# A change to a kernel

A Trainium2 kernel in raw Bass. Each change is traced through the code before it is run; then its result is given, and at the end why.

## The inputs

From the reference program:

~~~python
D_MODEL = 1024
BATCH = 1
SEQ = 256
DEPTH = 2
N_MIXERS = 2
N_A_LAYERS = (DEPTH + 1) // 2
N_B_LAYERS = DEPTH // 2
GLA_HEADS = 4
GLA_DK = (D_MODEL // 2) // GLA_HEADS
GLA_DV = D_MODEL // GLA_HEADS
GLA_GATE_RANK = 16
GLA_GATE_NORM = 16.0
GLA_CHUNK = 64
GLA_QK = GLA_HEADS * GLA_DK
GLA_V = GLA_HEADS * GLA_DV
GLA_IN = 2 * GLA_QK + 2 * GLA_V + 2 * GLA_GATE_RANK
DIFF_HEADS = 8
DIFF_DH = D_MODEL // DIFF_HEADS // 2
DIFF_QK = DIFF_HEADS * 2 * DIFF_DH
DIFF_V = DIFF_HEADS * 2 * DIFF_DH
DIFF_IN = 2 * DIFF_QK + DIFF_V
Q_BLOCK = 128
REL_BUCKETS = 32
REL_MAX_DIST = 128
D_FF = 2816
EPS = 1e-6
DEPTH_2 = 1
CTX_LEN = 256
GRID_W = 64
ATT_HEADS = 8
ATT_KV_HEADS = 2
ATT_GROUP = ATT_HEADS // ATT_KV_HEADS
ATT_HEAD_DIM = 64
WINDOW = 128
ATT_BLOCK = 128
ROPE_BASE = 10000.0
ROPE_AXIS_DIM = ATT_HEAD_DIM // 2
ML_HEADS = 4
ML_V_DIM = 128
ML_QK_DIM = 64
ML_CHUNK = 64
ML_CONV = 3
ATT_WIDTH = ATT_HEADS * ATT_HEAD_DIM
ATT_KV_WIDTH = ATT_KV_HEADS * ATT_HEAD_DIM
def setup_inputs(seed=0):
    out = dict(first_inputs(seed))
    for name, value in second_inputs(seed + 1).items():
        if name != "x":
            out[name + "_2"] = value
    return out
def setup_inputs(seed=0):
    import zlib
    import numpy as np
    out = dict(_drawn_inputs(seed))
    spreads = {}
    factors = {'gla_o_norm_g': 4.17,
     'diff_qk_norm_g': 4.176,
     'diff_subln_g': 6.499,
     'g_pre_mix_2': 5.955,
     'attn_sink_2': 8.0,
     'g_mlstm_out_2': 36.857,
     'g_post_mix_2': 18.347,
     'g_pre_ffn_2': 10.892,
     'g_post_ffn_2': 19.326}
    for name, (base, spread) in spreads.items():
        noise = np.random.default_rng([zlib.crc32(name.encode()), seed]).standard_normal(out[name].shape)
        drawn = base * np.exp(spread * noise) if base else spread * noise
        out[name] = __import__('jax').numpy.asarray(drawn.astype(out[name].dtype))
    for name, factor in factors.items():
        out[name] = (out[name] * factor).astype(out[name].dtype)
    return out
~~~

## The kernel

This version passes the check below. Parts that the changes do not touch are left out, as marked.

~~~python
from contextlib import ExitStack
import numpy as np
import concourse.bass as bass
from concourse import mybir
F32 = mybir.dt.float32
F32R = mybir.dt.float32r
U8 = mybir.dt.uint8
ALU = mybir.AluOpType
ACT = mybir.ActivationFunctionType
AX = mybir.AxisListType
P = 128
S = 256
# ... lines 13 to 23 left out
DH, DDH = 8, 64
# ... lines 25 to 41 left out
def build_blocks(nc, A, C, out, stages=ALL_STAGES, scratch=None):
# ... lines 43 to 52 left out
    with ctx:
        def sb(name, shape, dt=F32):
            return ctx.enter_context(nc.sbuf_tensor(name, shape, dt))
        sems = {}
        def sem(name):
            if name not in sems:
                sems[name] = ctx.enter_context(nc.semaphore(name))
            return sems[name]
# ... lines 61 to 70 left out
        ident = sb("ident", [P, P])
# ... lines 72 to 83 left out
        arena = sb("arena", [P, arena_cols])
# ... lines 85 to 97 left out
        bank = [ctx.enter_context(nc.psum_tensor(f"bank{n}", [P, 512], F32)) for n in range(4)]
# ... lines 99 to 135 left out
        def transposed_columns(pe, u, outs, tok, n_tok, h_wait=None, col0=0):
            pe.wait_ge(sem("unit_split"), u + 1)
            hi, lo = as_columns(w_hi, u), as_columns(w_lo, u)
            for ct, o in enumerate(outs):
                c = slice(col0 + ct * P, col0 + (ct + 1) * P)
                for k in range(KT):
                    if h_wait is not None and ct == 0:
# ... lines 143 to 147 left out
        def natural_columns(pe, u, outs, tok, h_wait=None, n_cols=UC):
            pe.wait_ge(sem("unit_split"), u + 1)
            hi, lo = as_columns(w_hi, u), as_columns(w_lo, u)
            for t, o in enumerate(outs):
                r = slice(tok + t * P, tok + (t + 1) * P)
                for k in range(KT):
                    if h_wait is not None and t == 0:
# ... lines 155 to 162 left out
                for half in range(2):
                    c = slice(half * 512, half * 512 + 512)
                    for k in range(2):
                        a = left(k)
                        r = slice(t * P, (t + 1) * P)
                        mm = product(pe, acc[:, t, c], (a[0][:, r], a[1][:, r]), (hi[:, k, c], lo[:, k, c]),
                                     first and k == 0, last and k == 1)
                    if last and (t, half) != (TT - 1, 1):
                        mm.then_inc(sem("quarter_summed"), 1)
            mm.then_inc(sem("unit_used"), 1)
        def x_wait(eng, name, t):
            k = index[name]
            if k == 0:
                eng.wait_ge(sem("x_loaded"), 16)
            else:
                eng.wait_ge(sem("x_updated"), 2 * (k - 1) + t + 1)
        def norm_gain(name):
            i, j = {"ffn0": (0, 0), "gla": (0, 1), "ffn1": (0, 2), "ffn2": (1, 0), "diff": (1, 1),
                    "ffn3": (1, 2)}[name]
            at = COL_NORM + (i * 3 + j) * KT
            return lambda k: cols[:, at + k:at + k + 1]
        def norms_before(name):
            return sum(2 if n == "mix" else 1 for n in stages[:index[name]])
        def h_ready_before(name):
            return sum({"gla": 16, "diff": 16, "mix": 24}.get(n, 8) for n in stages[:index[name]])
        def norm_place(k):
            return bank[k // 2][:, (k % 2) * S:(k % 2 + 1) * S]
        def norm_vector(dve, n, h0, tok, g, mod=None, x=None, c0=0, unit=None):
            for t in range(TT):
                if t == 1 and unit is not None:
                    split_lo(dve, unit)
                dve.wait_ge(sem("norm_rstd"), 2 * n + t + 1)
                dve.tensor_scalar(xn[:, t, :], x[:, t, :], rstd[:, c0 + t:c0 + t + 1], None, ALU.mult)\
                    .then_inc(sem("norm_scaled"), 1)
            def low(k):
                dve.wait_ge(sem("h_hi_ready"), h0 + k + 1)
                dve.tensor_tensor(h_lo[:, k, tok:tok + S], h_full[:, k, :], h_hi[:, k, tok:tok + S].bitcast(F32),
                                  ALU.subtract).then_inc(sem("h_ready"), 1)
            for k in range(KT):
                flat = norm_place(k)
                if mod is None:
                    if k % 2 == 0:
                        dve.wait_ge(sem("h_hi_ready"), h0 + k + 2)
                    dve.scalar_tensor_tensor(h_lo[:, k, tok:tok + S], flat, g(k),
                                             h_hi[:, k, tok:tok + S].bitcast(F32), ALU.mult,
                                             ALU.subtract).then_inc(sem("h_ready"), 1)
                else:
                    if k % 2 == 0:
                        dve.wait_ge(sem("norm_transposed"), 4 * n + k // 2 + 1)
                    dve.tensor_scalar(h_full[:, k, :], flat, mod[:, 0, k:k + 1], mod[:, 1, k:k + 1], ALU.mult,
                                      ALU.add).then_inc(sem("h_full_ready"), 1)
                    if k >= 2:
                        low(k - 2)
            if mod is not None:
                low(KT - 2)
                low(KT - 1)
        def norm_squares(eng, x, name=None, c0=0):
            for t in range(TT):
                if name is not None:
                    x_wait(eng, name, t)
                eng.activation(xn[:, t, :], x[:, t, :], ACT.Square, accum_out=ssq[:, c0 + t:c0 + t + 1])\
                    .then_inc(sem("norm_squares"), 1)
        def norm_scalar(eng, n, h0, tok, g, mod=None):
            m = mods_before(n)
            for k in range(KT):
                if mod is None:
                    if k % 2 == 0:
                        eng.wait_ge(sem("norm_transposed"), 4 * n + k // 2 + 1)
                    eng.activation(h_hi[:, k, tok:tok + S], norm_place(k), ACT.Copy, scale=g(k))\
                        .then_inc(sem("h_hi_ready"), 1)
                else:
                    eng.wait_ge(sem("h_full_ready"), m * KT + k + 1)
                    eng.activation(h_hi[:, k, tok:tok + S], h_full[:, k, :], ACT.Copy)\
                        .then_inc(sem("h_hi_ready"), 1)
        def norm_pool(pool, n, c0=0):
            for t in range(TT):
                c, done = slice(c0 + t, c0 + t + 1), 2 * n + t + 1
                pool.wait_ge(sem("norm_squares"), done)
                pool.tensor_scalar(mean_sq[:, c], ssq[:, c], 1.0 / D, EPS, ALU.mult, ALU.add)\
                    .then_inc(sem("norm_mean"), 1)
# ... lines 243 to 252 stand in the diff
                for k in range(KT):
                    last = pe.transpose(norm_place(k)[:, t * P:(t + 1) * P], xn[:, t, k * P:(k + 1) * P],
                                        ident[:, :])
                    if t == TT - 1 and k % 2:
                        last.then_inc(sem("norm_transposed"), 1)
        h_full = region(2 * D, KT, S)
        def mods_before(n):
            return max(0, n - norms_before("mix")) if with_ada else 0
        GATE, UP, DOWN = bank[0], bank[1], acc
        def ffn_weights(name):
            f = FFN_STAGES[name]
            if f < 4:
                wgu, wd = A["ffn_w_gu"][f // 2, f % 2], A["ffn_w_down"][f // 2, f % 2]
            else:
                wgu, wd = A["w_ffn_in_2"][0], A["w_ffn_out_2"][0]
            v = wgu.rearrange("(k p) c -> p k c", p=P)
            d = wd.rearrange("(n k p) c -> p n k c", p=P, k=2)
            return v, d
        def ada_block(name, i):
            if with_ada and name in ADA_STAGES and 1 <= i <= KT:
                return ADA_STAGES.index(name)
            return None
        def ada_last(name, i):
            return with_ada and name in ADA_STAGES and i == KT + 1
        def ffn_unit(name, i, what):
            u = base[name] + 2
            if what == "down" and i == NI - 1:
                return base[name] + n_stage_units(name) - 1
            step = i + 1 if what == "down" else i
            if step == 0:
                return base[name] + (what == "up")
            return u + 3 * (step - 1) + {"gate": 0, "up": 1, "down": 2}[what]
        act_tiles = act[:, :].rearrange("p (a b) -> p a b", a=2)
        def act_apart(name, i):
            return i == NI - 1 and name != "ffn3"
        def act_pair(name, i):
            if act_apart(name, i):
                return h_hi[:, 0:2, 0:S], h_lo[:, 0:2, 0:S]
            return act_hi[:, :, :], act_lo[:, :, :]
        def ffn_sync(sp, name):
            wgu, wd = ffn_weights(name)
            def gate_up(i):
                load_unit(sp, ffn_unit(name, i, "gate"), wgu[:, :, i * UC:(i + 1) * UC])
                load_unit(sp, ffn_unit(name, i, "up"), wgu[:, :, FF + i * UC:FF + (i + 1) * UC])
            gate_up(0)
            for i in range(1, NI):
                gate_up(i)
                load_unit(sp, ffn_unit(name, i - 1, "down"), wd[:, i - 1, :, :])
                if ada_block(name, i) is not None:
                    ada_load(sp, name, ada_block(name, i), i - 1)
            load_unit(sp, ffn_unit(name, NI - 1, "down"), wd[:, NI - 1, :, :])
        def ffn_scalar(eng, name):
            steps = index_ffn[name] * NI
            stage_norm_scalar(eng, name)
            for i in range(NI):
                eng.wait_ge(sem("unit_used"), ffn_unit(name, i, "gate") + 1)
                if i + steps > 0:
                    eng.wait_ge(sem("act_ready"), i + steps)
                eng.activation(silu_gate[:, :], GATE[:, :], ACT.Silu).then_inc(sem("silu_ready"), 1)
                if i < NI - 1:
                    split_hi(eng, ffn_unit(name, i + 1, "gate"))
                    split_hi(eng, ffn_unit(name, i + 1, "up"))
                else:
                    split_hi(eng, ffn_unit(name, i, "down"))
                eng.wait_ge(sem("act_ready"), i + steps + 1)
                if i >= 1 and not act_apart(name, i):
                    eng.wait_ge(sem("unit_used"), ffn_unit(name, i - 1, "down") + 1)
                eng.activation(act_pair(name, i)[0], act_tiles, ACT.Copy).then_inc(sem("act_hi_ready"), 1)
                if i < NI - 1:
                    split_hi(eng, ffn_unit(name, i, "down"))
                if ada_last(name, i - 1) and name == ADA_STAGES[-1]:
                    gate_rows_scalar(eng)
                if next_stage(name) == "mix":
                    if i == 3:
                        eng.wait_ge(sem("mix_loaded"), 16 * MIX_LOADS)
                        norm_squares(eng, mix_ctx, None, 2)
                    elif i in (5, 6):
                        ctx_half_scalar(eng, i - 5)
            split_next_hi(eng, name)
            if name == "ffn4":
                post_scalar(eng, name)
        def ffn_vector(eng, name):
            steps = index_ffn[name] * NI
            stage_norm_vector(eng, name)
            for i in range(NI):
# ... lines 338 to 350 left out
                if ada_block(name, i) is not None:
# ... lines 352 to 632 left out
        def mixer_transpose(pe, name, src, ready):
            ready()
            for b in range(4):
                for k in range(2):
                    for t in range(TT):
                        kk = 2 * b + k
                        last = pe.transpose(bank[b][:, k * S + t * P:k * S + (t + 1) * P],
                                            src[:, t, kk * P:(kk + 1) * P], ident[:, :])
                last.then_inc(sem("mixer_transposed"), 1)
        def mixer_split_scalar(eng, name, scale_of=None):
# ... lines 643 to 648 left out
        def mixer_split_vector(eng, name, scale_of=None):
# ... lines 650 to 733 left out
        diff_q = region(8192, DH, S)
        diff_k = region(10240, DH, S)
        diff_osq = region(8192, TT * D)
        diff_bias = region(12288, DH, TT, S)
# ... lines 738 to 742 left out
        diff_max = region(16648, DH, 4)
        diff_sum = region(16680, DH, 4)
        diff_inv = region(16712, DH, 4)
        diff_junk = region(16768, 2, DDH)
        bucket_in = region(12930, 2 * S)
        table_in = region(13442, DH)
# ... lines 749 to 757 left out
        def diff_scalar(eng, name):
            u = base[name]
            stage_norm_scalar(eng, name)
            split_hi(eng, u + 2)
            def unit(j):
                split_hi(eng, u + j + 3)
                eng.wait_ge(sem("unit_used"), u + j + 1)
                eng.activation(diff_qkv[:, j, :, :].rearrange("p t c -> p (t c)"), bank[j % 3][:, :], ACT.Copy)\
                    .then_inc(sem("diff_copied"), 1)
            for j in range(9):
                unit(j)
            for t in range(2):
                eng.wait_ge(sem("diff_copied"), 4 * t + 4)
                c = slice(t * 4 * TT * UC, (t + 1) * 4 * TT * UC)
                eng.activation(diff_sq[:, c], flat_qkv()[:, c], ACT.Square).then_inc(sem("diff_squared"), 1)
            for j in range(9, N_DIFF_IN):
                unit(j)
            eng.wait_ge(sem("diff_dots"), 2)
            eng.activation(diff_dot[:, :], diff_dot[:, :], ACT.Exp).then_inc(sem("diff_exp_dots"), 1)
            for hp in range(4):
                eng.wait_ge(sem("diff_transposed"), hp + 1)
                eng.wait_ge(sem("diff_gains"), 2)
                eng.activation(diff_q[:, 2 * hp:2 * hp + 2, :].rearrange("p h t -> p (h t)"), acc_bank[hp], ACT.Copy,
                               scale=diff_qg[:, :]).then_inc(sem("diff_q_ready"), 1)
            def exps(h):
                eng.wait_ge(sem("diff_max_ready"), h + 1)
                for n in range(4):
                    c, t = n // 2, n % 2
                    e = diff_e[:, h % 2, c, t * S:(t + 1) * S]
                    eng.activation(e, e, ACT.Exp, bias=diff_max[:, h, n:n + 1], accum_out=diff_sum[:, h, n:n + 1])\
                        .then_inc(sem("diff_exps"), 1)
            exps(0)
            for h in range(DH):
                if h + 1 < DH:
                    exps(h + 1)
                eng.wait_ge(sem("diff_p_transposed"), h + 1)
                if h >= 2:
                    eng.wait_ge(sem("diff_pv"), h - 1)
                eng.activation(diff_pt[:, h % 2, :], bank[h % 2][:, :], ACT.Copy).then_inc(sem("diff_pt_ready"), 1)
            eng.wait_ge(sem("diff_o_copied"), DH)
            for t in range(TT):
                eng.activation(diff_osq[:, t * D:(t + 1) * D], diff_o[:, t, :], ACT.Square)\
                    .then_inc(sem("diff_o_squared"), 1)
            mixer_split_scalar(eng, name, lambda b: diff_og[:, :])
            split_hi(eng, u + N_DIFF_IN + 3)
            split_next_hi(eng, name)
        def flat_qkv():
            return diff_qkv[:, :, :, :].rearrange("p a t c -> p (a t c)")
        def diff_vector(eng, name):
            u = base[name]
            stage_norm_vector(eng, name)
            split_lo(eng, u + 2)
            eng.wait_ge(sem("diff_loaded"), 16)
            for n in range(2):
                eng.scalar_tensor_tensor(diff_junk[:, n, :], diff_lv[:, 2 * n, :], 1.0, diff_lv[:, 2 * n + 1, :], ALU.mult,
                                         ALU.mult, accum_out=diff_dot[:, n:n + 1]).then_inc(sem("diff_dots"), 1)
            eng.tensor_scalar(diff_qg[:, :], cols[:, COL_QG:COL_QG + 1], DDH ** -0.5, None, ALU.mult)\
                .then_inc(sem("diff_gains"), 1)
            eng.tensor_scalar(diff_og[:, :], cols[:, COL_SUBLN:COL_SUBLN + 1], 1.0 - LAM_INIT, None, ALU.mult)\
                .then_inc(sem("diff_gains"), 1)
            for j in range(9):
                split_lo(eng, u + j + 3)
            n_group = 4 * TT * UC // DDH
            for t in range(2):
                eng.wait_ge(sem("diff_squared"), t + 1)
                c = slice(t * 4 * TT * UC, (t + 1) * 4 * TT * UC)
                eng.tensor_reduce(ssq[:, t * n_group:(t + 1) * n_group],
                                  diff_sq[:, c].rearrange("p (g d) -> p g d", d=DDH), AX.X, ALU.add)\
                    .then_inc(sem("diff_sums"), 1)
                split_lo(eng, u + 12 + t)
            eng.wait_ge(sem("mixer_rstd"), mixer_index(name, 1))
            g = flat_qkv()[:, 0:4 * TT * UC].rearrange("p (g d) -> p g d", d=DDH)
            eng.tensor_tensor(g, g, rstd[:, 0:n_group].unsqueeze(2).broadcast_to([P, n_group, DDH]), ALU.mult)\
                .then_inc(sem("diff_scaled_q"), 1)
            split_lo(eng, u + 14)
            eng.wait_ge(sem("diff_exp_dots"), 1)
            eng.scalar_tensor_tensor(diff_neg_lam[:, :], diff_dot[:, 1:2], LAM_INIT, diff_dot[:, 0:1], ALU.subtract,
                                     ALU.subtract).then_inc(sem("diff_lam"), 1)
            for hp in range(4):
                eng.wait_ge(sem("diff_transposed"), 5 + hp)
                eng.tensor_scalar(diff_k[:, 2 * hp:2 * hp + 2, :].rearrange("p h t -> p (h t)"), bank[hp][:, :],
                                  cols[:, COL_KG:COL_KG + 1], None, ALU.mult).then_inc(sem("diff_k_ready"), 1)
# ... lines 840 to 845 stand in the diff
                                             in0=acc_bank[2 * (h % 2) + c][:, t * S:(t + 1) * S],
                                             in1=diff_bias[:, h, t, :], scale=1.0, scalar=-3.0e38, op0=ALU.add,
                                             op1=ALU.max, accum_out=diff_max[:, h, n:n + 1])\
                        .then_inc(sem("diff_maxed"), 1)
                eng.wait_ge(sem("diff_maxed"), 4 * h + 4)
                eng.tensor_scalar(diff_max[:, h, :], diff_max[:, h, :], -1.0, None, ALU.mult)\
                    .then_inc(sem("diff_max_ready"), 1)
            def combine(h):
                eng.wait_ge(sem("diff_exps"), 4 * h + 4)
                eng.reciprocal(diff_inv[:, h, :], diff_sum[:, h, :]).then_inc(sem("diff_inv_ready"), 1)
                eng.wait_ge(sem("diff_inv_ready"), h + 1)
                if h == 0:
                    eng.wait_ge(sem("diff_lam"), 1)
                eng.tensor_scalar(diff_inv[:, h, 2:4], diff_inv[:, h, 2:4], diff_neg_lam[:, :], None, ALU.mult)\
                    .then_inc(sem("diff_inv2_ready"), 1)
                eng.wait_ge(sem("diff_inv2_ready"), h + 1)
                for t in range(TT):
                    e2 = diff_e[:, h % 2, 1, t * S:(t + 1) * S]
                    eng.tensor_scalar(e2, e2, diff_inv[:, h, 2 + t:3 + t], None, ALU.mult)\
                        .then_inc(sem("diff_e2"), 1)
                if h >= 2:
                    eng.wait_ge(sem("diff_p_transposed"), h - 1)
                for t in range(TT):
                    eng.wait_ge(sem("diff_e2"), 2 * h + t + 1)
                    c = slice(t * S, (t + 1) * S)
                    eng.scalar_tensor_tensor(diff_p[:, h % 2, c], diff_e[:, h % 2, 0, c], diff_inv[:, h, t:t + 1],
                                             diff_e[:, h % 2, 1, c], ALU.mult, ALU.add)\
                        .then_inc(sem("diff_p_ready"), 1)
            def output(h):
                eng.wait_ge(sem("diff_pv"), h + 1)
                eng.tensor_copy(diff_o[:, :, h * P:(h + 1) * P],
                                bank[2 + h % 2][:, 0:TT * P].rearrange("p (t c) -> p t c", t=TT))\
                    .then_inc(sem("diff_o_copied"), 1)
            logits(0)
            for h in range(DH):
                if h + 1 < DH:
                    logits(h + 1)
                combine(h)
                if h >= 1:
                    output(h - 1)
            output(DH - 1)
            for t in range(TT):
                eng.wait_ge(sem("diff_o_squared"), t + 1)
                eng.tensor_reduce(ssq[:, t * DH:(t + 1) * DH],
                                  diff_osq[:, t * D:(t + 1) * D].rearrange("p (g d) -> p g d", d=P), AX.X, ALU.add)\
                    .then_inc(sem("diff_o_sums"), 1)
            eng.wait_ge(sem("mixer_rstd"), mixer_index(name, 2))
            for t in range(TT):
                g = diff_o[:, t, :].rearrange("p (g d) -> p g d", d=P)
                eng.tensor_tensor(g, g, rstd[:, t * DH:(t + 1) * DH].unsqueeze(2).broadcast_to([P, DH, P]), ALU.mult)\
                    .then_inc(sem("diff_normed"), 1)
            mixer_split_vector(eng, name, lambda b: diff_og[:, :])
            split_lo(eng, u + N_DIFF_IN + 3)
            split_next_lo(eng, name)
            residual_vector(eng, name, 1.0)
        def diff_pool(pool, name):
            stage_norm_pool(pool, name)
            k = index[name]
            for s in stages[:k]:
                if s == "gla":
                    pool.wait_ge(sem("x_updated"), 2 * index[s] + 2)
            if k == 0:
                store_strips(pool)
            pool.wait_ge(sem("strips_stored"), 16)
            pool.wait_ge(sem("cols_ready"), 1)
            for t in range(TT):
                for p in range(0, P, STRIP_COPIES):
                    src = bass.AP(scratch.tensor, S - 1 - t * P - p,
                                  [[2 * S - 1, STRIP_COPIES], [P * 2 * S, DH], [1, S]])
                    pool.dma_start(diff_bias[p:p + STRIP_COPIES, :, t, :], src).then_inc(sem("bias_loaded"), 16)
            pool.dma_start(diff_lv[:, :, :].rearrange("p a d -> p (a d)"),
                           A["diff_lambda"].rearrange("l a d -> l (a d)").broadcast_to([P, 4 * DDH]))\
                .then_inc(sem("diff_loaded"), 16)
            mixer_rstd(pool, name, 1, sem("diff_sums"), 2, 64, DDH)
            pool.wait_ge(sem("mixer_rstd"), mixer_index(name, 1))
            g = flat_qkv()[:, 4 * TT * UC:8 * TT * UC].rearrange("p (g d) -> p g d", d=DDH)
            pool.tensor_tensor(g, g, rstd[:, 32:64].unsqueeze(2).broadcast_to([P, 32, DDH]), ALU.mult)\
                .then_inc(sem("diff_scaled_k"), 1)
            mixer_rstd(pool, name, 2, sem("diff_o_sums"), 2, 2 * DH, P)
        def diff_tensor(pe, name):
            u = base[name]
            stage_norm_tensor(pe, name)
            h0 = h_ready_before(name)
            def unit(j, h_wait=None):
                b = bank[j % 3]
                natural_columns(pe, u + j, [b[:, 0:UC], b[:, UC:2 * UC]], S, h_wait)\
                    .then_inc(sem("unit_used"), 1)
            for j in range(N_DIFF_IN):
                if j >= 3:
                    pe.wait_ge(sem("diff_copied"), j - 2)
                unit(j, None if j else h0)
            pe.wait_ge(sem("h_ready"), h0 + KT)
            for n in range(8):
                if n == 0:
                    pe.wait_ge(sem("diff_scaled_q"), 1)
                if n == 4:
                    pe.wait_ge(sem("diff_scaled_k"), 1)
                    pe.wait_ge(sem("diff_copied"), N_DIFF_IN)
                b = acc_bank[n] if n < 4 else bank[n - 4]
                for hh in range(2):
                    for t in range(TT):
                        c = hh * S + t * P
                        last = pe.transpose(b[:, c:c + P], diff_qkv[:, n, t, hh * P:(hh + 1) * P], ident[:, :])
                last.then_inc(sem("diff_transposed"), 1)
            def scores(h):
                if h == 0:
                    pe.wait_ge(sem("diff_q_ready"), 4)
                    pe.wait_ge(sem("diff_k_ready"), 4)
                if h >= 2:
                    pe.wait_ge(sem("diff_maxed"), 4 * (h - 2) + 4)
                for t in range(TT):
                    for c in range(2):
                        r = slice(c * DDH, (c + 1) * DDH)
                        last = pe.matmul(acc_bank[2 * (h % 2) + c][:, t * S:(t + 1) * S],
                                         diff_q[r, h, t * P:(t + 1) * P], diff_k[r, h, :], start=True, stop=True)
                last.then_inc(sem("diff_scores"), 1)
# ... lines 962 to 978 stand in the diff
                for t in range(TT):
                    for k in range(TT):
                        last = pe.matmul(bank[2 + h % 2][:, t * P:(t + 1) * P],
                                         diff_pt[:, h % 2, k * S + t * P:k * S + (t + 1) * P],
                                         diff_qkv[:, 8 + h // 2, k, (h % 2) * P:(h % 2 + 1) * P],
                                         start=k == 0, stop=k == 1)
                last.then_inc(sem("diff_pv"), 1)
            mixer_transpose(pe, name, diff_o, lambda: pe.wait_ge(sem("diff_normed"), 2))
            mixer_project(pe, name, u + N_DIFF_IN)
        c_silu = ssq[:, 32:32 + 2 * KT]
        rows_in = region(8192, P)
        ada_rows_in = region(8192 + P, P)
        ada_raw = region(4096, 2, ADA_WIDTH)
        ada_acc = region(8192 + 2 * P, 2, ADA_WIDTH)
        gate_diag = region(4096, 2, KT, P)
        ones = region(18608, P)
        def ada_sides(block):
            return 2 if block == 0 else 1
        def ada_load(sp, name, block, k):
            n = block * KT + k
            if n >= 2:
                sp.wait_ge(sem("ada_added"), ada_added_before((n - 2) // KT, (n - 2) % KT + 1))
            if k == 0 and index[name] > 0:
                sp.wait_ge(sem("x_updated"), 2 * index[name])
            c = block * ADA_WIDTH
            sp.dma_start(ada_raw[:, n % 2, :], A["w_ada_2"][0, k * P:(k + 1) * P, c:c + ADA_WIDTH])\
                .then_inc(sem(f"ada_landed{n % 2}"), 16)
        def ada_added_before(block, k):
            return sum(KT * ada_sides(b) for b in range(block)) + k * ada_sides(block)
        def ada_add_vector(eng, block, k):
            n = block * KT + k
            eng.wait_ge(sem(f"ada_landed{n % 2}"), 16 * (n // 2 + 1))
            if n == 0:
                eng.wait_ge(sem("c_silu_ready"), 1)
            if k == 0 and block > 0:
                eng.wait_ge(sem("ada_summed"), block)
            if k > 0:
                eng.wait_ge(sem("ada_added"), ada_added_before(block, k))
            for who in range(ada_sides(block)):
                c = c_silu[:, who * KT + k:who * KT + k + 1]
                if k == 0:
                    eng.tensor_scalar(ada_acc[:, who, :], ada_raw[:, n % 2, :], c, None, ALU.mult)\
                        .then_inc(sem("ada_added"), 1)
                else:
                    eng.scalar_tensor_tensor(ada_acc[:, who, :], ada_raw[:, n % 2, :], c, ada_acc[:, who, :], ALU.mult,
                                             ALU.add).then_inc(sem("ada_added"), 1)
        def ada_sum_tensor(pe, name):
            block = ADA_STAGES.index(name)
            pe.wait_ge(sem("ada_added"), ada_added_before(block, KT))
            pe.wait_ge(sem("ones_set"), 1)
            for who in range(ada_sides(block)):
                for j in range(2 * KT):
                    at = who * 2 * KT + j
                    last = pe.matmul(bank[2][:, at:at + 1], ada_acc[:, who, j * P:(j + 1) * P], ones[:, 0:1],
                                     start=True, stop=True)
            last.then_inc(sem("ada_summed"), 1)
        def ada_columns_vector(eng, name):
            block = ADA_STAGES.index(name)
            eng.wait_ge(sem("ada_summed"), block + 1)
            first, second = bank[2][:, 0:KT], bank[2][:, KT:2 * KT]
            bias = [ada_bias[:, (2 * block + j) * KT:(2 * block + j + 1) * KT] for j in range(2)]
            if block == 0:
                for who in range(2):
                    s = bank[2][:, who * 2 * KT:(who + 1) * 2 * KT]
                    eng.tensor_tensor(ada_col[:, who, 1, :], s[:, 0:KT], bias[0], ALU.add)\
                        .then_inc(sem("ada_columns"), 1)
                    eng.tensor_tensor(ada_col[:, who, 0, :], s[:, KT:2 * KT], bias[1], ALU.add)\
                        .then_inc(sem("ada_columns"), 1)
                eng.wait_ge(sem("ada_columns"), 4)
                for who in range(2):
                    eng.scalar_tensor_tensor(ada_col[:, who, 0, :], ada_col[:, who, 0, :], 1.0,
                                             cols[:, COL_PREMIX:COL_PREMIX + KT], ALU.add, ALU.mult)\
                        .then_inc(sem("ada_columns"), 1)
            elif block == 1:
                eng.tensor_tensor(gate_col[:, 0, :], first, bias[0], ALU.add).then_inc(sem("ada_columns"), 1)
                eng.tensor_tensor(ada_col[:, 2, 1, :], second, bias[1], ALU.add).then_inc(sem("ada_columns"), 1)
            else:
                eng.tensor_tensor(ada_col[:, 2, 0, :], first, bias[0], ALU.add).then_inc(sem("ada_columns"), 1)
                eng.tensor_tensor(gate_col[:, 1, :], second, bias[1], ALU.add).then_inc(sem("ada_columns"), 1)
                eng.wait_ge(sem("ada_columns"), 10)
# ... lines 1059 to 1065 left out
                for n in range(2):
                    for k in range(KT):
                        ins = eng.tensor_scalar(gate_diag[:, n, k, :], ident[:, :], gate_col[:, n, k:k + 1], None,
# ... lines 1069 to 1178 left out
        def ctx_half_tensor(pe, half):
# ... lines 1180 to 1183 left out
            for k in range(4 * half, 4 * half + 4):
                for t in range(TT):
                    last = pe.transpose(ctx_place(k)[:, t * P:(t + 1) * P], xn[:, t, k * P:(k + 1) * P], ident[:, :])
# ... lines 1187 to 1405 left out
        def mix_vector(eng, name):
# ... lines 1407 to 1497 left out
            def scores(h):
                c = slice(4 * h, 4 * h + 4)
                eng.wait_ge(sem("ml_scores"), h + 1)
                for n in range(4):
                    d, t = n // 2, n % 2
                    eng.wait_ge(sem("ml_exps"), 5 * h + n + 1)
                    w = ml_w[h % 3][:, d, t, :]
                    eng.scalar_tensor_tensor(w, acc_bank[2 + t], MDK ** -0.5, w, ALU.mult, ALU.mult,
                                             accum_out=ml_den[:, 4 * h + n:4 * h + n + 1]).then_inc(sem("ml_weighted"), 1)
                eng.wait_ge(sem("ml_weighted"), 4 * h + 4)
                eng.wait_ge(sem("ml_exps"), 5 * h + 5)
                chained(eng, "ml", eng.scalar_tensor_tensor(ml_inv[:, c], ml_den[:, c], -1.0, ml_floor[:, c],
                                                             ALU.mult, ALU.max))
                chained(eng, "ml", eng.tensor_tensor(ml_den[:, c], ml_den[:, c], ml_inv[:, c], ALU.max))
                chained(eng, "ml", eng.reciprocal(ml_inv[:, c], ml_den[:, c]))
                for t in range(TT):
                    w = ml_w[h % 3][:, 1, t, :]
                    ins = eng.tensor_scalar(w, w, ml_inv[:, 4 * h + 2 + t:4 * h + 3 + t], None, ALU.mult)
                chained(eng, "ml", ins)
                for t in range(TT):
                    eng.scalar_tensor_tensor(ml_w[h % 3][:, 0, t, :], ml_w[h % 3][:, 0, t, :],
                                             ml_inv[:, 4 * h + t:4 * h + t + 1], ml_w[h % 3][:, 1, t, :], ALU.mult,
                                             ALU.add).then_inc(sem("ml_combined"), 1)
# ... lines 1521 to 1561 left out
            scores(0)
# ... lines 1563 to 1568 left out
            scores(1)
            split_lo(eng, u + 12)
            decays(3)
            scores(2)
            gate_head(0)
            gate_head(1)
            scores(3)
# ... lines 1576 to 1582 left out
        def mix_tensor(pe, name):
# ... lines 1584 to 1602 left out
            for d, rows in enumerate((ml_ff, ml_f)):
                for t in range(TT):
                    at = (2 * d + t) * 8
                    last = pe.matmul(bank[3][:, at:at + 8], rows[0:8, S + t * P:S + (t + 1) * P], ident[0:8, 0:8],
# ... lines 1607 to 1610 left out
            for t in range(4):
                last = pe.transpose(acc_bank[2][:, t * P:(t + 1) * P], att_kv[:, t, 0:P], ident[:, :])
            last.then_inc(sem("att_k_transposed"), 1)
            pe.wait_ge(sem("roped"), 2 * TT)
            for j, dst in enumerate((acc_bank[3], bank[0])):
                for b in range(2):
                    for t in range(TT):
                        src = att_q[:, t, (2 * j + b) * P:(2 * j + b + 1) * P]
                        last = pe.transpose(dst[:, b * S + t * P:b * S + (t + 1) * P], src, ident[:, :])
                last.then_inc(sem("att_q_transposed"), 1)
            def scores(h):
                g, b = h // ATG, h % ATG
                r = slice(g * AHD, (g + 1) * AHD)
                for t in range(TT):
                    if h >= 2:
                        pe.wait_ge(sem("att_maxed"), 2 * (h - 2) + t + 1)
                    pe.matmul(acc_bank[2 * (h % 2) + t], att_qt[r, b, t * P:(t + 1) * P], att_kt[r, :], start=True,
                              stop=True).then_inc(sem("att_scores"), 1)
# ... lines 1629 to 1670 left out
            def ml_turn(h):
# ... lines 1672 to 1676 left out
                for t in range(TT):
                    for k in range(4):
                        last = pe.transpose(bank[t][:, k * P:(k + 1) * P], ml_w[h % 3][:, 0, t, k * P:(k + 1) * P],
                                            ident[:, :])
# ... lines 1681 to 1695 left out
            def heads_turn(pair):
# ... lines 1697 to 1701 left out
                for hh in range(2):
                    c = 512 + (2 * pair + hh) * MDV
                    for t in range(TT):
                        last = pe.transpose(bank[3][:, hh * S + t * P:hh * S + (t + 1) * P], mix_out[:, t, c:c + MDV],
                                            ident[:, :])
# ... lines 1707 to 1714 left out
            scores(0)
            scores(1)
            value_tile(0)
            for h in range(AH):
# ... lines 1719 to 1722 left out
                for t in range(TT):
                    for k in range(4):
                        last = pe.transpose(bank[t][:, k * P:(k + 1) * P], att_e[:, h % 2, t, k * P:(k + 1) * P],
                                            ident[:, :])
                last.then_inc(sem("att_e_transposed"), 1)
                if h + 2 < AH:
                    scores(h + 2)
# ... lines 1730 to 1739 left out
            for b in range(2):
                for kk in range(2):
                    for t in range(TT):
                        c = (2 * b + kk) * P
                        last = pe.transpose(bank[b][:, kk * S + t * P:kk * S + (t + 1) * P], mix_out[:, t, c:c + P],
                                            ident[:, :])
# ... lines 1746 to 1786 left out
        def start_sync(sp):
            sp.dma_start(x_sb[:, :, :], A["x"].rearrange("b (t p) d -> p (b t) d", p=P)).then_inc(sem("x_loaded"), 16)
            sp.dma_start(ident[:, :], C["ident"]).then_inc(sem("ident_loaded"), 16)
# ... lines 1790 to 1809 left out
        def store_strips(pool):
            if "diff" in stages:
                pool.wait_ge(sem("strips_copied"), 1)
                pool.dma_start(scratch[:, 0:STRIP_COPIES, :],
                               strip_out[0:DH, :].unsqueeze(1).broadcast_to([DH, STRIP_COPIES, 2 * S]))\
# ... lines 1815 to 1827 left out
        def condition_vector(eng):
            if "diff" in stages:
                eng.wait_ge(sem("strips_made"), 1)
                eng.tensor_copy(strip_out[0:DH, :], acc_bank[2][0:DH, :]).then_inc(sem("strips_copied"), 1)
        def start_tensor(pe):
            pe.wait_ge(sem("ident_loaded"), 16)
            pe.wait_ge(sem("rows_loaded"), 16 * ROW_LOADS)
            if with_ada:
                pe.transpose(acc_bank[3][:, P:P + 48], ada_rows_in[0:48, :], ident[0:48, 0:48])
            pe.transpose(acc_bank[3][:, 0:NCOLS], rows_in[0:NCOLS, :], ident[0:NCOLS, 0:NCOLS])\
                .then_inc(sem("rows_transposed"), 1)
        def strips_tensor(pe):
            if "diff" in stages:
                pe.wait_ge(sem("bucket_loaded"), 32)
                pe.matmul(acc_bank[2][0:DH, :], table_in[0:32, :], bucket_in[0:32, :], start=True, stop=True)\
# ... lines 1843 to 1883 left out
        def stage_norm_tensor(pe, name):
            if index[name] > 0:
                keep_warm(pe, 16)
# ... lines 1887 to 1934 left out
def constants():
    c = {"ident": np.eye(P, dtype=np.float32)}
# ... lines 1937 to 1980 left out
def kernel(**inputs):
# ... lines 1982 to 1992 left out
    scratch = nc.dram_tensor("strips", (DH, P, 2 * S), F32, kind="Internal").ap()
# ... lines 1994 to 1997 left out
~~~

## The check

Each version is built for the chip and then run in the instruction-level simulator with its race detector on. The run must end, and the outputs must be finite and agree with the reference within bounds. A version can fail by a data race, a semaphore race, a deadlock, NaN or inf, wrong values, a read of memory that it has not written, or a refusal by the build. The simulator fills memory that was never written with NaN and refuses most reads of bytes that still belong to an earlier tile. The race detector takes semaphore waits and drains, with what follows from them, as order. Queue order serves between TensorE's matmuls and transposes, except in the row-tile case below; on another engine it does not order a compute instruction's write after an earlier compute instruction's read, whatever the distance. It also counts as data races, when nothing orders them, two engines on one PSUM bank and 32-partition quadrant, reads included; two matmuls from different row tiles of one tiling mode into one bank and quadrant; and two Pool instructions in which different Q7 cores both read or both write the same 16 partitions, the cores being counted from each operand's start partition. A wait on an engine's compute instruction covers its earlier compute instructions. Most reads of SBUF or PSUM bytes last written under another tensor's name are refused, padding included.

## Change 1, to the kernel above

~~~diff
--- before.py
+++ after.py
@@ -243,10 +243,9 @@
                 pool.wait_ge(sem("norm_mean"), done)
                 pool.tensor_tensor(rstd[:, c], mean_sq[:, c], minus_half[:, c], ALU.pow)\
                     .then_inc(sem("norm_rstd"), 1)
-        def keep_warm(pe, count, b=None):
-            b = bank[3] if b is None else b
+        def keep_warm(pe, count):
             for _ in range(count):
-                pe.matmul(b[:, 0:P], ident[:, :], ident[:, :], start=True, stop=True)
+                pe.matmul(bank[3][:, 0:P], ident[:, :], ident[:, :], start=True, stop=True)
         def norm_tensor(pe, n):
             for t in range(TT):
                 pe.wait_ge(sem("norm_scaled"), 2 * n + t + 1)
@@ -840,6 +839,8 @@
             eng.wait_ge(sem("bias_loaded"), 16 * TT * P // STRIP_COPIES)
             def logits(h):
                 eng.wait_ge(sem("diff_scores"), h + 1)
+                if h >= 2:
+                    eng.wait_ge(sem("diff_p_ready"), 2 * (h - 2) + 2)
                 for n in range(4):
                     c, t = n // 2, n % 2
                     eng.tensor_tensor_reduce(out=diff_e[:, h % 2, c, t * S:(t + 1) * S],
@@ -962,17 +963,16 @@
             scores(0)
             scores(1)
             for h in range(DH):
+                if h + 2 < DH:
+                    scores(h + 2)
+                pe.wait_ge(sem("diff_p_ready"), 2 * h + 2)
                 if h >= 2:
                     pe.wait_ge(sem("diff_pt_ready"), h - 1)
-                keep_warm(pe, 10, bank[h % 2])
-                pe.wait_ge(sem("diff_p_ready"), 2 * h + 2)
                 for k in range(TT):
                     for t in range(TT):
                         last = pe.transpose(bank[h % 2][:, k * S + t * P:k * S + (t + 1) * P],
                                             diff_p[:, h % 2, t * S + k * P:t * S + (k + 1) * P], ident[:, :])
                 last.then_inc(sem("diff_p_transposed"), 1)
-                if h + 2 < DH:
-                    scores(h + 2)
                 pe.wait_ge(sem("diff_pt_ready"), h + 1)
                 if h >= 2:
                     pe.wait_ge(sem("diff_o_copied"), h - 1)
~~~

### Trace

1. The diff, hunk by hunk.
 - Hunk 1: `keep_warm` loses parameter `b` and always writes `bank[3][:, 0:P]`.
 - Hunk 2: `logits(h)` gains, for h >= 2, a DVE wait on `diff_p_ready` at 2*(h-2)+2, before its writes of `diff_e[:, h % 2]`.
 - Hunk 3: in the PE head loop, `scores(h + 2)` (`acc_bank[2*(h%2)+c]`) moves to the top. The `diff_p_ready` wait now precedes the `diff_pt_ready` wait. The ten warming matmuls into `bank[h % 2]` go.

2. Callers of `keep_warm`. The printed one is `keep_warm(pe, 16)`, which fits the new signature. The old three-argument call is removed. Other callers, if any, are in lines left out.

3. The waits in the moved code. None is removed. For h=0, PE issues scores(2), then waits `diff_p_ready` >= 2, transposes, waits `diff_pt_ready` >= 1, then does PV. For h=2: scores(4), `diff_p_ready` >= 6, `diff_pt_ready` >= 1, transposes, `diff_pt_ready` >= 3, `diff_o_copied` >= 1, PV. For h=7: no scores, `diff_p_ready` >= 16, `diff_pt_ready` >= 6, then `diff_pt_ready` >= 8 and `diff_o_copied` >= 6.

4. Can scores(h+2) overwrite logits still being read? scores(2) writes acc banks 0 and 1 of the accumulator, which logits(0) reads. Inside scores, `pe.wait_ge(sem("diff_maxed"), 4 * (h - 2) + 4)` gives 4, all four reads of logits(0). scores(5) waits 16, the end of logits(3), on banks 2 and 3. scores(7) waits 24, the end of logits(5). Meanwhile logits(h+1) reads the other pair, so no bank is shared by DVE and PE.

5. Does the early scores let DVE overwrite `diff_e` while it is still read? Formerly scores(h+2) followed the PE wait on `diff_p_ready` 2h+2, so `diff_scores` carried that order to logits(h+2). That chain is gone: scores(2) now needs only `diff_maxed` 4. Logits(2) writes slot 0, whose last readers are the two `scalar_tensor_tensor` instructions of combine(0), on the same engine, where queue order does not cover write after read. The new wait gives `diff_p_ready` >= 2, exactly both of them. For logits(3) it is 4, combine(1); for logits(7) it is 12, combine(5). Each covers both halves t=0 and t=1, and the earlier e2 writes were awaited through `diff_e2`.

6. ACT also writes those bytes in `exps`. exps(0) writes slot 0 in place; combine(0) waits `diff_exps` >= 4 on DVE before logits(2) is issued. exps(2) follows `diff_max_ready` >= 3, hence logits(2). Both directions stay ordered.

7. Does the new DVE wait block on itself? Program order on DVE is logits 0, logits 1, combine 0, logits 2, combine 1, output 0, logits 3, combine 2. Logits(2) needs combine(0), already issued; logits(7) comes in iteration 6 and needs combine(5), from iteration 5. No cycle.

8. Deadlock across engines. Middle trip, PE h=3: scores(5) needs logits(3), issued in DVE iteration 2 ahead of combine(2). `diff_p_ready` >= 8 needs combine(3), which needs logits(4) first; scores(4) ran at PE h=2. combine(3) needs `diff_p_transposed` >= 2, from PE h=1. Then ACT iteration 3 runs exps(4), needing logits(4), and copies after `diff_p_transposed` >= 4 and `diff_pv` >= 2. PV(3) needs `diff_o_copied` >= 2, output(1) in DVE iteration 2. Last trip: combine(7) needs `diff_p_transposed` >= 6, and PV(7) needs output(5) in iteration 6. All are available.

9. PSUM `bank[h % 2]`. Transposes for h=2 overwrite what ACT copied for h=0: `diff_pt_ready` >= 1 precedes them. For h=0 and 1 the earlier readers are the `diff_k` gains, covered by `diff_k_ready` >= 4 in scores(0). Removing the warming matmuls removes only writes that the transposes replaced; the transposes cover all 512 columns.

10. Row tiles. scores uses partitions 0–63 for c=0 and 64–127 for c=1, into different accumulator banks; neighbouring transposes write `bank[h % 2]`. No two row tiles meet in a bank.

11. Semaphores. `diff_p_ready` is incremented only by DVE and `diff_maxed` only by DVE, both in program order, so no threshold is met by a mix of producers. `diff_p` keeps its guard `diff_p_transposed` h-1; `diff_pt` keeps `diff_pv` h-1.

12. Weighing. The riskiest access is the logits(h) write of `diff_e[:, h % 2]` after scores is freed from the P wait; `eng.wait_ge(sem("diff_p_ready"), 2 * (h - 2) + 2)` closes it. Arithmetic is unchanged. The remaining doubt is an unseen `keep_warm` caller. The forecast is a pass.

Verdict before the run: it passes the check (chance of passing: 94 in 100).

### Result

The version passed the check. It also gave the right result on a Trainium2 chip.

## Why change 1 passed

A near version failed with a data race:

~~~text
RaceCondition: Single-core race (core 0)
WRITE(arena) without proper synchronization with prior op READ(arena) which is DVE instruction #452, but this WRITE is only synchronized with DVE instructions through #451.
[cut]
~~~

From that version to this one:

~~~diff
--- before.py
+++ after.py
@@ -840,4 +840,6 @@
             def logits(h):
                 eng.wait_ge(sem("diff_scores"), h + 1)
+                if h >= 2:
+                    eng.wait_ge(sem("diff_p_ready"), 2 * (h - 2) + 2)
                 for n in range(4):
                     c, t = n // 2, n % 2
~~~

The riskiest place is the reuse of `diff_e[:, h % 2]`. In the kernel before the change, PE waited on `diff_p_ready` at 2h+2 before issuing `scores(h + 2)`, so the `diff_scores` wait in `logits(h + 2)` carried the end of `combine(h)` to DVE. With `scores(h + 2)` first, that chain is gone: `scores(2)` needs only `diff_maxed` >= 4.

The added `eng.wait_ge(sem("diff_p_ready"), 2 * (h - 2) + 2)` restores it: `logits(2)` waits for 2, both final `scalar_tensor_tensor` reads of slot 0; `logits(7)` waits for 12, those of `combine(5)`. These are on DVE as well, and by the check's rule queue order there does not order a write after an earlier read.

The near version lacks only that wait. Its message reports an arena write after a read by DVE #452, synchronized only through #451. The likely pair is the `logits(2)` write and the t=0 `scalar_tensor_tensor` of `combine(0)`. The `diff_e2` waits covered the multiply just before that read, which fits #451. The message names `arena`, but neither the region in it nor the head.

The accumulator banks keep their own guard, the `diff_maxed` wait inside `scores`.

The trace in hindsight. The forecast was right. Step 5 decided it: it found the order lost with the moved `scores(h + 2)` and matched the new thresholds, 2, 4 and 12, to both reads of `combine(0)`, `combine(1)` and `combine(5)`. The near version's race bears that step out. Steps 7 and 8 found no cycle, and the completed run agrees. Step 2 rested on left-out lines for other `keep_warm` callers; the build and run settle that none broke.

To carry over. When a producer such as `scores(h + 2)` is moved ahead of a wait on another engine, check which buffer reuse that wait had been ordering through the producer's semaphore, and that a wait or an explicit drain still covers the last reader, even when reader and writer share the DVE queue.
